# Transformer layer with latent attention, gated convolution branch and output projection

A Trainium2 kernel in Tile, and a series of changes to it. Each change is traced through the code, then its result is given.

Weights are listed in `plan` as numbered units: `load_raw` brings a unit into a `raw` tile (three slots) with a DMA on `nc.sync`, `split_unit` turns it into high and low F32R halves in `whi` and `wlo` (five slots each), and `take` hands the halves to matmuls kept in program order. A Python loop over 16 heads interleaves gates, channel products, scores, softmax and values. In head groups 1 to 3 the first two quarters of the first two heads' channel blocks go through seven products, whose weight sums build up in `set_t` and `set_s(j)`; four of their activation forms are fetched from DRAM by `set_form`. Tags such as `at0` to `at3` have one slot each and serve several tiles in turn. Dependencies between accesses are found by the framework, and `tc.keep_in_program_order` pins further orders.

## The inputs

The reference program's inputs, by name, type and shape:

~~~text
x: float32 [1, 256, 2048]
positions: int32 [1, 256]
pre_norm_g: float32 [2048]
w_in: float32 [2048, 15424]
q_a_norm_g: float32 [512]
w_q_b: float32 [512, 3072]
kv_a_norm_g: float32 [512]
w_kv_b: float32 [512, 4096]
conv_w: float32 [3, 2048]
w_o_mla: float32 [2048, 2048]
w_o_conv: float32 [2048, 2048]
w_out: float32 [2048, 2048]
post_norm_g: float32 [2048]
~~~

## The kernel

This version passes the check below. Parts that the changes do not touch are left out, as marked.

~~~python
import math
from contextlib import ExitStack
import numpy as np
import concourse.bass as bass
import concourse.tile as tile
from concourse import mybir
from concourse._compat import with_exitstack
from concourse.masks import make_causal_mask, make_identity
F32 = mybir.dt.float32
F32R = mybir.dt.float32r
I32 = mybir.dt.int32
AF = mybir.ActivationFunctionType
ALU = mybir.AluOpType
PSUM = bass.MemoryType.PSUM
P = 128
S = 256
NT = S // P
D = 2048
KD = D // P
H = 16
DN = 128
DR = 64
DV = 128
R = 512
KR = R // P
HG = 2
NG = H // HG
HV = 4
NV = H // HV
EPS = 1e-6
SCALE = 1.0 / math.sqrt(DN + DR)
MASKED = -3e38
LOWEST = -3.4e38
UNIT = 2048
LINE = 32
HALF = UNIT // 2
SQ = S // 4
XW = S + R
PV = {}
# ... lines 40 to 46 left out
PV_N = _at
def _two_pi():
    from fractions import Fraction
    return Fraction("6.28318530717958647692528676655900576839433879875021164195")
# ... lines 51 to 61 left out
FINE = _parts_exact(9, 7)
COARSE = _parts_exact(16, 3)
_terms = [(2.0**29 * c, 0, c) for c in FINE] + [(2.0**14 * c, 1, c) for c in FINE]
TERMS = [(w, c) for m, w, c in sorted(_terms, reverse=True) if m > 2.0**-29]
@with_exitstack
def tile_layer(ctx: ExitStack, tc: tile.TileContext, xw, w0, xb, x, pos, pvec, post_g, wc, wz, wcv, wkr, wqk, wqr, wv, cwr, wsq, out):
    nc = tc.nc
    def matmul(*a, **kw):
        return tc.keep_in_program_order(nc.tensor.matmul(*a, **kw))
    const = ctx.enter_context(tc.tile_pool(name="const", bufs=1))
    top = ctx.enter_context(tc.tile_pool(name="top", bufs=1, side="right"))
    ssq = top.tile([P, NT, LINE // 2], F32, name="ssq")
    part = top.tile([P, LINE], F32, name="part")[:, :NT]
    row_s = [top.tile([P, LINE], F32, name=f"fss{t}")[:, :1] for t in range(NT)]
    row_r = [top.tile([P, LINE], F32, name=f"frr{t}")[:, :1] for t in range(NT)]
    ident = top.tile([P, P], F32, name="ident")
    top.tile([P, 184 - P], F32, name="top_pad")
    wpool = ctx.enter_context(tc.tile_pool(name="wpool", bufs=1))
    psum = ctx.enter_context(tc.tile_pool(name="psum", bufs=1, space=PSUM))
    dram = ctx.enter_context(tc.tile_pool(name="dram", bufs=1, space=bass.MemoryType.DRAM))
    plan = []
    def add(ap, width=UNIT):
        plan.append((ap, width))
        return len(plan) - 1
    u_qa = [add(xw[i - 3] if i > 2 else None, 2 * XW) for i in range(KD // 2)]
    u_ckv = [add(wc[k]) for k in range(4)]
    u_kr = add(wkr, HALF)
    u_gate, u_head, u_grp = [[0] * 4 for _ in range(NV)], [[[] for _ in range(4)] for _ in range(H)], {}
    SETS = (1, 2, 3)
    set_unit, set_at = {}, {}
    SLOTS = (
        (("V5", ("q", 2)), ("Q1", "V3"), ("V6",), (("q", 3),)),
        (("V7", "Q2"), (("p", 2),), ("V4",), (("p", 3),)),
    )
    set_raw = {"Q1": ("p", 0), "V3": ("q", 1), "Q2": ("p", 1)}
    made = {h: [] for h in range(H)}
    for h in range(H):
        g, second = divmod(h, HG)
        if g + 1 < NG:
            made[h].append(("a" if second else "r", g + 1))
    first = [("a", 0), ("r", 0), ("v", 0)]
    order = []
    for h in range(H):
        if h % HV == 0:
            order += [("z", 4 * (h // HV) + i) for i in range(3)]
            order += [("v", h // HV)] if h else []
            order += [("z", 4 * (h // HV) + 3)]
        order += (first if h == 0 else []) + [(h, 0), (h, 1), (h, 2)] + made[h] + [(h, 3)]
    for i, j in order:
        if i == "z":
            u_gate[j // 4][j % 4] = add(wz[j // 4, j % 4])
        elif i in ("a", "r", "v"):
            u_grp[i, j] = add({"a": wqk, "r": wqr, "v": wv}[i][j], R if i == "r" else UNIT)
        elif i // 4 in SETS and i % 4 < 2:
            v = i // 4
            block = {"q": wcv[4 * v], "p": wcv[4 * v + 1]}
            for what in SLOTS[i % 4][j]:
                if isinstance(what, tuple):
                    u = add(block[what[0]][what[1]])
                else:
                    src = set_raw.get(what)
                    u = add(block[src[0]][src[1]] if src else None)
                    set_unit[u], set_at[v, what] = (v, what), u
                u_head[i][j].append((what, u))
        else:
            u_head[i][j].append((None, add(wcv[i, j])))
    PART = (0, 2, 1, 3)
    u_first = [add(wsq[0, 0, PART[k]]) for k in range(2)]
    u_d = [[[None] * 4 for n in range(4)] for c in range(4)]
    for n, c in [(n, c) for n in (2, 3) for c in range(4)]:
        for k in range(4):
            u_d[c][n][k] = add(wsq[n, c, k])
    out_order = [(0, 0), (0, 1), (1, 0), (1, 1), (0, 2), (1, 2), (0, 3), (1, 3)]
    out_order += [(2, 2), (2, 1), (2, 3), (3, 1), (3, 2), (3, 3)]
    u_out = {ck: add(wsq[4, ck[0], ck[1]]) for ck in out_order}
    raws, splits, early = {}, {}, {}
    done = {"raw": 0, "split": 0, "end": u_first[1] + 1}
    def made_here(i):
        return i in set_unit and set_unit[i][1] not in set_raw
    def raw_end(i, raw):
        while i < done["end"] and raw > 0:
            raw -= not made_here(i)
# ... lines 144 to 147 left out
    def load_raw(i):
# ... lines 149 to 152 left out
        if t is None:
            t = wpool.tile([P, UNIT], F32, name=f"raw{i}", tag="raw", bufs=3)
        if i == 0:
            pieces = [(S, XW, w0), (XW, 2 * XW, xb[0])]
        elif i in (1, 2):
            pieces = [(j * XW, (j + 1) * XW, xb[2 * i - 1 + j]) for j in range(2)]
        elif i in u_first:
            pieces = []
        else:
            pieces = [(0, w, ap)]
        for a, b, piece in pieces:
            d = nc.sync.dma_start(out=t[:, a:b], in_=piece)
            if i >= u_gate[0][0]:
                tc.keep_in_program_order(d)
        raws[i] = t
        if i == u_qa[5]:
            tc.keep_in_program_order(nc.sync.dma_start(out=tables_pi, in_=pos))
        if i == u_ckv[1]:
            for t in range(NT):
                tc.keep_in_program_order(nc.sync.dma_start(out=x_tok[t], in_=x[:, t, :]))
    def split_unit(i):
# ... lines 174 to 178 left out
        if i == u_kr:
            t = t[:, :w].rearrange("p (k c) -> p k c", k=KD)
            for h in range(2):
                both = wpool.tile([P, HALF], F32R, name=f"whi{i}_{h}", tag="whi", bufs=5)
# ... lines 183 to 188 left out
        if i <= u_qa[-1]:
            hi, lo = (wpool.tile([P, HALF], F32R, name=f"{o}{i}", tag=o, bufs=5) for o in ("whi", "wlo"))
# ... lines 191 to 197 left out
        for h in range(0, w, HALF):
            n = min(HALF, w - h)
            if i == u_out[3, 2]:
                both = spool.tile([P, 2, HALF], F32R, name=f"whl{i}_{h}", tag=LAST[len(last_parts)], bufs=1)
                last_parts.append(both)
                hi, lo = both[:, 0, :], both[:, 1, :]
            else:
                hi = wpool.tile([P, HALF], F32R, name=f"whi{i}_{h}", tag="whi", bufs=5)
                lo = wpool.tile([P, HALF], F32R, name=f"wlo{i}_{h}", tag="wlo", bufs=5)
            split_act(hi[:, :n], lo[:, :n], t[:, h : h + n], i in (u_head[0][1][0][1], *u_first, *u_d[0][2][:2]), i in (u_grp["r", 0], u_grp["v", 0], u_head[0][0][0][1]))
            parts.append((hi, lo))
        splits[i] = parts
        if i in set_unit and set_unit[i][1] == "V3":
            sum_raw(t)
    def ahead(i, raw=3, split=1):
# ... lines 213 to 223 left out
    def take(i):
        ahead(i)
        return pieces(splits.pop(i))
    def pieces(parts):
        def piece(j, n):
            o = j * n
            h, o = o // HALF, o % HALF
            return parts[h][0][:, o : o + n], parts[h][1][:, o : o + n]
        return piece
    def bank(name, tag="mm", bufs=2):
        return psum.tile([P, 512], F32, name=name, tag=tag, bufs=bufs)
# ... lines 235 to 245 left out
    def first_parts(blocks):
        for ps, w, both, first, _ in blocks:
            matmul(ps[:, :], w[0], both, start=first, stop=False)
    def second_parts(blocks):
        for ps, w, both, _, last in blocks:
            matmul(ps[:, :S], w[1], both[:, :S], start=False, stop=last)
# ... lines 252 to 258 left out
    pv = const.tile([P, -(-PV_N // LINE) * LINE + S], F32, name="pv")
    nc.scalar.dma_start(out=pv[:, :], in_=pvec)
    x_first = pv[:, -(-PV_N // LINE) * LINE :]
    def col(name, k=0):
        o, _ = PV[name]
        return pv[:, o + k : o + k + 1]
    const.tile([P, P], F32, name="place")
    mhalf = const.tile([P, 1], F32, name="mhalf")
    nc.gpsimd.memset(mhalf[:, :], -0.5)
    hpi = const.tile([P, 1], F32, name="hpi")
    nc.gpsimd.memset(hpi[:, :], math.pi / 2)
    warm = const.tile([P, 1], F32, name="warm")
# ... lines 271 to 275 left out
    const.tile([P, LINE - 8 + 112 + P], F32, name="const_pad")
    r_x = const.tile([P, S], F32, name="r_x")
    r_both = const.tile([P, LINE], F32, name="r_both")
# ... lines 279 to 281 left out
    hp = main.enter_context(tc.tile_pool(name="hp", bufs=1, reuse_waits="tile"))
    def both_tile(n, i):
        return hp.tile([P, 4, 2 * S], F32R, name=f"{n}_both{i}", tag=f"both{i}", bufs=1)
    class Both:
        def __init__(self, n):
            self.tiles = [both_tile(n, i) for i in range(4)]
        def __getitem__(self, key):
            p, k, s = key
            return self.tiles[k // 4][p, k % 4, s]
    x_both = Both("x")
    fstack = ctx.enter_context(ExitStack())
    fp = fstack.enter_context(tc.tile_pool(name="fp", bufs=1, side="right"))
    def at_tile(name, v, shape=(P, HALF), dt=F32):
        return fp.tile(list(shape), dt, name=name, tag=f"at{v}", bufs=1)
    at_now = [at_tile(f"at_{v}", v) for v in range(3)] + [None]
    def at_t(v):
        return at_now[v][:, :].rearrange("p (t c) -> p t c", t=NT)
    cv_f = fp.tile([P, KD // 2, S], F32, name="cv_f")
    def other_half(name, shape, dt):
        return fp.tile(shape, dt, name=name, tag="other", bufs=1)
    x_half = other_half("x_half", [P, UNIT], F32)
    bstack = ctx.enter_context(ExitStack())
    bp = bstack.enter_context(tc.tile_pool(name="bp", bufs=1, side="right"))
    estack = main.enter_context(ExitStack())
    early_pool = estack.enter_context(tc.tile_pool(name="early_pool", bufs=1))
    lstack = ctx.enter_context(ExitStack())
    lp = lstack.enter_context(tc.tile_pool(name="lp", bufs=1, side="right"))
    qa = lp.tile([P, KR, 2 * S], F32R, name="qa")
    ckv = lp.tile([P, KR, 2 * S], F32R, name="ckv")
    cos_t = bp.tile([P, S], F32, name="cos_t")
    sin_t = bp.tile([P, S], F32, name="sin_t")
    kr = bp.tile([P, 2, S], F32R, name="kr")
    mask = bp.tile([P, 3 * P], F32, name="mask")
# ... lines 315 to 317 left out
    lat_f = {n: at_t(i) for i, n in enumerate(("qa", "ckv"))}
    kr_f, kr_g = at_now[2][:, :S], at_now[2][:, S : 2 * S]
    x_tok = [cv_f[:, :, :].rearrange("p k s -> p (k s)"), x_half[:, :]]
    room = early_pool.tile([P, 3 * HALF], F32, name="room")
    early[u_qa[3]], early[u_qa[4]] = x_tok[0][:, : 2 * XW], x_half[:, : 2 * XW]
    early[u_qa[5]] = room[:, : 2 * XW]
    def temp(name, shape=(P, S), dt=F32, bufs=2, tag=None):
        tag, n = tag or name.rstrip("0123456789_"), shape[-1]
        if n % LINE == 0:
            return bp.tile(list(shape), dt, name=name, tag=tag, bufs=bufs)
        return bp.tile([P, -(-n // LINE) * LINE], dt, name=name, tag=tag, bufs=bufs)[:, :n]
    def turned(src, via, n, far=None, queue=nc.gpsimd):
# ... lines 330 to 332 left out
        if far is None:
            far = dram.tile([P, P * n], F32, name="far", tag=f"far{n}", bufs=4)[:, :]
# ... lines 335 to 339 left out
        def come(dst):
            tc.keep_in_program_order(queue.dma_start(out=dst, in_=far))
        return go, come
    def by_rows(t, n):
        return t.rearrange("p (i k x) -> p k i x", i=4, k=n)
    def quarters(t):
        return t.rearrange("p k (i x) -> p k i x", i=4)
# ... lines 347 to 364 left out
    def inverse_root(r, v):
        tc.keep_in_program_order(
            nc.gpsimd.tensor_tensor(r, v, mhalf[:, :].to_broadcast([P, NT]), op=ALU.pow)
        )
    def input_norm():
# ... lines 370 to 377 left out
        far = dram.tile([NT, S // NT], F32, name="far_r")
# ... lines 379 to 386 left out
    def whole(dst, ps):
        t = temp("half")
        nc.scalar.activation(t[:, :], ps[:, S:], AF.Copy)
        nc.vector.tensor_tensor(dst, ps[:, :S], t[:, :], op=ALU.add)
    def rows(dst):
        tc.keep_in_program_order(nc.vector.tensor_tensor(dst, dst, r_x[:, :], op=ALU.mult))
# ... lines 393 to 401 left out
        def scale(*a, **kw):
            tc.keep_in_program_order(nc.gpsimd.tensor_scalar(*a, **kw))
        def minus(*a):
            tc.keep_in_program_order(nc.gpsimd.tensor_tensor(*a, op=ALU.subtract))
        tc.keep_in_program_order(nc.gpsimd.tensor_copy(y[:, :], pi[:, :]))
        scale(r[:, :], y[:, :], col("freq"), None, op0=ALU.mult)
        def less(r, n, c):
            scale(y[:, :], n[:, :], c, None, op0=ALU.mult)
            minus(r[:, :], r[:, :], y[:, :])
# ... lines 411 to 429 left out
        def copied(dst, src):
            tc.keep_in_program_order(nc.gpsimd.tensor_copy(dst, src))
# ... lines 432 to 462 left out
    def latent_norm(name, pss, then=None):
# ... lines 464 to 472 left out
        far = dram.tile([P, NT * R], F32, name=f"far_{name}")
# ... lines 474 to 520 left out
    def key_rope():
        rows(kr_f)
        rope(kr_f, kr_f, True)
        split_act(kr[:, 0, :], kr[:, 1, :], kr_f)
    def pair(name, shape, bufs=1):
        return [temp(f"{name}_{n}", shape, F32R, bufs, tag=f"{name}_{n}") for n in ("hi", "lo")]
# ... lines 527 to 541 left out
    def group_a(g, together=False):
# ... lines 543 to 545 left out
        q = narrow([f"qn{g}_{j}" for j in range(HG)], w, 0, qa, ({}, {}) if g else (cv2, cv2))
        in_set = h // 4 in SETS and h % 4 < 2
        kws = (cv2, cv2) if in_set else ({"tag": "y", "bufs": 1}, {"tag": "st", "bufs": 1})
        keys = lambda: narrow([f"kn{g}_{j}" for j in range(HG)], w, HG, ckv, kws)
# ... lines 550 to 571 left out
    def group_v(v):
        vv = pair("vv", (P, NT, HV * DV))
        w = take(u_grp["v", v])
        for t in range(NT):
            ps = bank(f"vv{v}_{t}", **({"tag": "cv", "bufs": 2} if v else {}))
            for k in range(KR):
                c = [ckv[:, k, o + t * P : o + (t + 1) * P] for o in (0, S)]
                product(ps[:, :], c, w(k, HV * DV), k == 0, k == KR - 1)
            split_act(vv[0][:, t, :], vv[1][:, t, :], ps[:, :], v == 0)
        groups["v", v] = vv
        yield
    def make(i, j, *more):
        return {"a": group_a, "r": group_r, "v": group_v}[i](j, *more)
    def finish_all(*steps):
        for g in steps:
            for _ in g:
                pass
    def scores(h):
        (qn, kn), qr = groups["a", h // HG], groups["r", h // HG]
        j = h % HG
        sc = bank(f"sc{h}", tag="st", bufs=1)
        wide_sc = bank(f"sw{h}", **({"tag": "y", "bufs": 1} if h and h % HV == 0 else {}))
        t0, t1 = slice(0, P), slice(P, S)
        mm = matmul
# ... lines 596 to 604 left out
    def softmax(h, sc, wide_sc, behind):
# ... lines 606 to 609 left out
        for dst, src in ((half, sc[:, P:S]), (wide_half, wide_sc[:, S:])):
            now = nc.scalar.activation(dst[:, :], src, AF.Copy)
            if behind:
                tc.keep_in_program_order(now)
        mx, sm, rs = temp("mx", (P, NT)), temp("sm", (P, NT)), temp("rs", (P, NT))
        nb = temp("nb", (P, NT))
# ... lines 616 to 641 left out
    def values(h, pt):
        vv = groups["v", h // HV]
        j = h % HV
        o = bank(f"o{h}", tag="o", bufs=1)
        vs = slice(j * DV, (j + 1) * DV)
# ... lines 647 to 652 left out
        mm(both[:, :, P:], vv[0][:, 1, vs], pt[:, :, S:], start=False, stop=True)
        at = at_t(h // HV).rearrange("p t (i k x) -> p t i k x", i=4, k=HV)[:, :, :, j, :]
        f = temp("f")
        whole(f[:, :], o)
        nc.vector.tensor_tensor(at, f[:, :].rearrange("p (t i x) -> p t i x", t=NT, i=4), at, op=ALU.mult)
    far_cv, far_m = (
        [dram.tile([P, NT * 512], F32, name=f"far_{n}{g}") for g in range(4)] for n in ("cv", "m")
    )
    z_ps = {}
    def quarter(pss, w, i, first=(0, 0), ts=range(NT), **kw):
        for t in ts:
            for k4 in range(4):
                k = 4 * i + k4
                a = [x_both[:, k, o + t * P : o + (t + 1) * P] for o in (0, S)]
                product(pss[t][:, :], a, w(k4, 512), first[t] is not None and k == 4 * first[t], k == KD - 1, **(kw if first[t] is None else {}))
    def gates(v, i):
        if i == 0:
            z_ps["now"] = [bank(f"z{v}_{t}") for t in range(NT)]
        quarter(z_ps["now"], take(u_gate[v][i]), i)
    def gates_done(v):
        if v > 1:
            at_now[v] = at_tile(f"at_new{v}", v)
        for t in range(NT):
            ps, g, r = z_ps["now"][t], at_t(v)[:, t, :], r_col[:, t : t + 1]
            now = nc.scalar.activation(g, ps[:, :], AF.Silu, scale=r)
            if v == 0:
                tc.keep_in_program_order(now)
    def gates_turn(v, t):
        g = at_t(v)[:, t, :]
# ... lines 682 to 685 left out
    def cv_t(j, t):
        return cv_slots[:, j % 2, t, :]
    cv_ps = {}
    def channels(h, i):
        if h // 4 in SETS and h % 4 < 2:
            for what, u in u_head[h][i]:
                set_step(h // 4, what, take(u))
            return
        if i == 0:
            cv_ps["now"] = [bank(f"cv{h}_{t}", tag="cv", bufs=2) for t in range(NT)]
        quarter(cv_ps["now"], take(u_head[h][i][0][1]), i)
        if h == H - 2 and i in (0, 2):
            u = u_first[i // 2]
            tc.keep_in_program_order(nc.sync.dma_start(out=early[u][:, :], in_=plan[u][0]))
        if i == 3:
            if h == H - 1:
                ahead(u_first[0])
                split_branch(2)
            channels_done(*divmod(h, 4))
    set_ps, set_res, set_part = {}, {}, {}
    set_t = room[:, :UNIT]
    spare = {}
    def set_s(j):
        if j not in spare:
            spare[j] = at_tile(f"set_s{j}", (2, 0, 1)[j - 1])
        return [room[:, UNIT:], spare[j][:, :]]
    def set_load(j):
        tc.keep_in_program_order(nc.sync.dma_start(out=set_t, in_=wcv[4 * j + 1, 0]))
        for i, part in enumerate(set_s(j)):
            tc.keep_in_program_order(nc.sync.dma_start(out=part, in_=wcv[4 * j, 0][:, i * HALF : (i + 1) * HALF]))
    def set_add(dst, src):
        tc.keep_in_program_order(nc.gpsimd.dma_start(out=dst, in_=src, accum_op=ALU.add))
    def set_add_t(j):
        set_add(set_t, wcv[4 * j, 0])
    def set_add_s(j, i):
        set_add(set_s(j)[i], wcv[4 * j, 1][:, i * HALF : (i + 1) * HALF])
    def form_slot(n):
        if n == "3":
            return set_part["3"][:, :, :, :]
        if "now" not in set_part:
            set_part["now"] = other_half("set_forms", [P, 2, 4, 2, P], F32R)
        return set_part["now"][:, n == "6"]
    def set_form(n, at=None):
        if at is not None:
            set_part["3"] = at_tile(f"form3_{at}", at, (P, 4, 2, P), F32R)
        tc.keep_in_program_order(
            nc.sync.dma_start(
                out=form_slot(n).rearrange("p k j c -> p (k j c)").bitcast(F32), in_=far_form[n][:, : 8 * P]
            )
        )
    def split_sum(j, name):
        halves = set_s(j) if name == "V7" else [set_t[:, :HALF], set_t[:, HALF:]]
        parts = []
        for h, half in enumerate(halves):
            hi = wpool.tile([P, HALF], F32R, name=f"chi{j}_{name}_{h}", tag="whi", bufs=5)
            lo = wpool.tile([P, HALF], F32R, name=f"clo{j}_{name}_{h}", tag="wlo", bufs=5)
            split_act(hi[:, :], lo[:, :], half)
            parts.append((hi, lo))
        if name == "V6":
            set_add(set_t, wcv[4 * j + 1, 1])
        return parts
    def sum_raw(t):
        nc.vector.tensor_tensor(set_t, set_t, t[:, :], op=ALU.add)
    SET_BANK = {"X": ("x", 1), "Y": ("y", 1), "Z": ("cv", 2), "W": ("cv", 2)}
    def set_bank(j, b):
        if (j, b) not in set_ps:
            tag, bufs = SET_BANK[b]
            set_ps[j, b] = bank(f"set{j}_{b}", tag=tag, bufs=bufs)
        return set_ps[j, b]
    def set_product(j, f, b, w):
        first = (j, b) not in set_ps
        ps = set_bank(j, b)
        for k in range(4):
            if f in ("5", "3", "6", "7"):
                a = [form_slot(f)[:, k, i, :] for i in range(2)]
            else:
                i, t = {"11": (0, 0), "12": (1, 0), "22": (1, 1)}[f]
                a = [x_both[:, 4 * i + k, o + t * P : o + (t + 1) * P] for o in (0, S)]
            product(ps[:, :], a, w(k, 512), first and k == 0, k == 3, **({} if first else {"skip_group_check": True}))
    def set_copy(j, name, b, dst):
        set_res[j, name] = dst
        nc.scalar.activation(dst, set_ps[j, b][:, :], AF.Copy)
    def set_join(dst, a, b, op):
        nc.vector.tensor_tensor(dst, a, b, op=op)
    def set_step(j, what, w):
        if what == "Q1":
            set_product(j, "11", "X", w)
            set_copy(j, "a", "X", temp("cg", (P, 512), bufs=1)[:, :])
        elif what == "V5":
            set_product(j, "5", "Z", w)
            set_copy(j, "c", "Z", cv_t(j, 1))
            set_form("7")
        elif what == "V6":
            set_product(j, "6", "X", w)
            set_copy(j, "b", "X", cv_t(j, 0))
        elif what == "V3":
            set_product(j, "3", "Z", w)
        elif what == "V7":
            set_product(j, "7", "X", w)
            c = set_res[j, "c"]
            set_join(c, c, set_ps[j, "X"][:, :], ALU.subtract)
            set_join(c, set_ps[j, "W"][:, :], c, ALU.add)
# ... lines 788 to 804 left out
    def channels_done(j, n):
        for t in range(NT):
            ps, r = cv_ps["now"][t], r_col[:, t : t + 1]
            w, u = cv_w[:, t, :], cv_t(j, t)
            if n == 0:
# ... lines 810 to 826 left out
        def bring(dst, src):
            tc.keep_in_program_order(nc.gpsimd.dma_start(out=dst, in_=src))
        def tap(d):
            cw = temp("cw", (P, 512), bufs=2)
            bring(cw[:, :], cwr[2 - d : 3 - d, 512 * j : 512 * (j + 1)].to_broadcast([P, 512]))
            return cw
        def join(dst, a, b, op):
            tc.keep_in_program_order(nc.vector.tensor_tensor(dst, a, b, op=op))
# ... lines 835 to 859 left out
    cv_w = bp.tile([P, NT, 512], F32, name="cv_w")
    KH = KD // 2
    FORMS = ("11", "5", "6", "7", "22", "3", "12")
    far_form = {n: dram.tile([P, KH * 2 * P], F32, name=f"far_form{n}") for n in FORMS}
    def make_forms():
        kq = 2
        keep = tc.keep_in_program_order
        area = room[:, :HALF].rearrange("p (i k s) -> p i k s", i=2, k=kq)
        sums_2 = [room[:, HALF + i * S : HALF + (i + 1) * S].rearrange("p (k c) -> p k c", k=kq) for i in range(2)]
        size = kq * 2 * P
        n_form = 0
        for c in range(KH // kq):
            for i in range(2):
                hi, lo = (
                    x_both.tiles[c // 2 * 2 + i][:, c % 2 * kq : c % 2 * kq + kq, o : o + S].bitcast(F32) for o in (0, S)
                )
                keep(nc.vector.tensor_tensor(area[:, i], hi, lo, op=ALU.add))
            yield
# ... lines 878 to 911 left out
    def arrive():
        coming.pop(0)()
    def score(h, later=False):
        made_here = scores(h)
        def rest():
            ps_by_head[h], come = made_here(later)
            coming.append(come)
        return rest if later else rest()
    def form_step(h, i):
# ... lines 921 to 923 left out
        j = h // 4 + 1
        if h % 4 == 3 and j in SETS:
            if i == 0:
                set_load(j)
            elif i == 1:
                set_add_t(j)
            else:
                set_form("5")
                if j == SETS[0]:
                    set_form("6")
                if j != 2:
                    set_form("3", 3 if j == 1 else 0)
    far_at = {v: dram.tile([P, HALF], F32, name=f"far_at{v}") for v in (0, 1)}
    m_raw = []
    def turned_unit(far, both, first, tag=None, queue=nc.sync):
        box = []
        def load():
            name = f"turned_{both.name}{first}"
            if tag:
                t = spool.tile([P, UNIT], F32, name=name, tag=tag, bufs=1)
            else:
                t = wpool.tile([P, UNIT], F32, name=name, tag="raw", bufs=3)
# ... lines 946 to 957 left out
    def split_turned(src, both, t, keep=False):
        ts, lo = slice(t * P, (t + 1) * P), slice(t * P + S, (t + 1) * P + S)
        split_act(quarters(both[:, :, ts]), quarters(both[:, :, lo]), by_rows(src, 4), keep)
    class Late(list):
        def __init__(self, name, make):
            list.__init__(self, [None] * 4)
            self.name, self.make = name, make
        def __getitem__(self, i):
            if list.__getitem__(self, i) is None:
                self[i] = self.make(i)
            return list.__getitem__(self, i)
    at_b, cv_b = (Late(n, lambda i, n=n: both_tile(n, i)) for n in ("at", "cv"))
    def split_branch(i):
        for t in range(NT):
            split_turned(at_t(i)[:, t, :], at_b[i], t, True)
    cv_u = [u for a, b in ((0, 2), (2, 4)) for u in turned_unit(far_cv[a:b], cv_b, a)]
    for h in range(H):
        v, at = divmod(h, HV)
        if h == H - 2:
            estack.close()
            lstack.close()
            mstack = ctx.enter_context(ExitStack())
            fleft = main.enter_context(tc.tile_pool(name="fleft", bufs=1, reuse_waits="tile"))
            form["11"] = fleft.tile([P, KH, 2, P], F32R, name="form_11", tag="f11", bufs=1)
            for u in range(2):
                early[u_first[u]] = sums["rt", u] = fleft.tile([P, UNIT], F32, name=f"first_rt{u}", tag=f"rt{u}", bufs=1)
            mvp = mstack.enter_context(tc.tile_pool(name="mvp", bufs=1))
            tap = taps(3, (1, 0), [[mvp.tile([P, 512], F32, name=f"mv_{d}") for d in (1, 2)], None])
            next(tap)
        if at == 0:
            for i in range(4):
# ... lines 989 to 1005 left out
                elif v and i == 3:
                    next(tap)
                if v in SETS and i in (1, 3):
                    set_add_s(v, i // 2)
            if not v:
# ... lines 1011 to 1020 left out
        if h in (6, 10):
            tc.keep_in_program_order(nc.sync.dma_start(out=far_at[h // 4 - 1][:, :], in_=at_now[h // 4 - 1][:, :]))
        if h == H - 2:
            for i in range(2):
                at_now[i] = at_tile(f"at_back{i}", i)
                tc.keep_in_program_order(nc.sync.dma_start(out=at_now[i][:, :], in_=far_at[i][:, :]))
        channels(h, 0)
        form_step(h, 0)
# ... lines 1029 to 1053 left out
        if h == H - 1:
            split_branch(1)
            bring_form("11")
        steps = [make(*i, *([at == 3] if i[0] == "a" else [])) for i in made[h]]
        if at:
            steps.append(values(h - 1, pt))
# ... lines 1060 to 1099 left out
    wides = right.enter_context(tc.tile_pool(name="wides", bufs=1, side="right", reuse_waits="tile"))
    spool = right.enter_context(tc.tile_pool(name="spool", bufs=1, side="right", reuse_waits="tile"))
    LAST = ("f5", "f6")
    last_parts = []
    def form_tile(pool, n):
        return pool.tile([P, KH, 2, P], F32R, name=f"form_{n}", tag=f"f{n}", bufs=1)
    def sum_tile(name, tag, u):
        pool = fleft if tag == "rt" else spool
        return pool.tile([P, UNIT], F32, name=name, tag=f"{tag}{u}", bufs=1)
    def first_sums(tag):
        for u in range(2):
            sums[tag, u] = sum_tile(f"first_{tag}{u}", tag, u)
# ... lines 1112 to 1118 left out
    def wide(name, tag, bufs=1):
        return wides.tile([P, 512], F32, name=name, tag=tag, bufs=bufs)
    kept = {}
    def keep(key, t):
        kept[key] = dram.tile([P, 512], F32, name="kept_" + "_".join(map(str, key)))
        tc.keep_in_program_order(nc.sync.dma_start(out=kept[key][:, :], in_=t[:, :]))
    def again(key, t):
        tc.keep_in_program_order(nc.gpsimd.dma_start(out=t[:, :], in_=kept[key][:, :]))
    seq, pending, now = [], {}, [0]
    def later(n, fn):
        pending.setdefault(now[0] + n, []).append(fn)
    def unit(load=None, split=None, mm=None, after=None):
        seq.append([load, split, mm, after])
    blocks_begun = [0]
    def plain_banks(name):
        odd = blocks_begun[0] % 2
        blocks_begun[0] += 1
        return [bank(f"{name}_{t}", **({"tag": "xy"[t], "bufs": 1} if odd else {})) for t in range(NT)]
    def plain(i, pss, both, kk, after=None):
        def load():
            if done["raw"] <= i:
                load_raw(i)
                done["raw"] += 1
# ... lines 1142 to 1157 left out
    def block(c, n, both, afters, last):
        pss = []
        out = []
        for kk in range(4):
            plain(u_d[c][n][kk], pss, both, kk, (lambda: last(pss)) if kk == 3 else afters.get(kk))
            out.append(seq.pop())
        return out
    met = {}
    def meet(c, t, combine):
        met[c, t] = met.get((c, t), 0) + 1
        if met[c, t] == 2:
            combine(c, t)
    def branch_block(c, both, n, combine):
        sums_of[n, c] = []
        def last(pss):
            for t in range(NT):
                sums_of[n, c].append(pss[t])
                meet((n, c), t, combine)
# ... lines 1176 to 1198 left out
    def paired(i, n, c, combine):
# ... lines 1200 to 1206 left out
        def add_by_transfer(dst, b, k):
            tc.keep_in_program_order(nc.gpsimd.dma_start(out=dst[:, :], in_=wsq[n, c + b, PART[k]], accum_op=ALU.add))
        def split(name, u, src, plus, then):
            def go():
                if i == 0 and name == "Q1":
                    raw[src] = sums.pop(("rt", u))
                    return pieces(splits.pop(u_first[u]))
                t = raw[src]
                if plus:
                    nc.vector.tensor_tensor(t[:, :], t[:, :], raw[plus][:, :], op=ALU.add)
                out = []
                for h in range(2):
                    hi = wpool.tile([P, HALF], F32R, name=f"shi{i}_{name}{u}_{h}", tag="whi", bufs=5)
                    lo = wpool.tile([P, HALF], F32R, name=f"slo{i}_{name}{u}_{h}", tag="wlo", bufs=5)
# ... lines 1221 to 1247 left out
        def copy(name, b):
            res[name] = gate_tile(name)
            tc.keep_in_program_order(nc.scalar.activation(res[name][:, :], banks[b][:, :], AF.Copy))
        def join(name, a, b, op):
            nc.vector.tensor_tensor(res[name][:, :], a[:, :], b[:, :], op=op)
# ... lines 1253 to 1257 left out
        def done_c():
            join("c", res["c"], banks["X"], ALU.subtract)
            later(1, lambda: gate("c", 1, 1))
        def done_x():
            res["d"] = gate_tile("d")
            gate("d", 0, 1, banks["X"])
        def done_z():
            join("b", banks["Z"], res["b"], ALU.subtract)
            later(1, lambda: gate("b", 1, 0))
        def done_y():
            join("a", res["a"], banks["Y"], ALU.add)
            later(1, lambda: gate("a", 0, 0))
        by_transfer = i == 2
        items = [
            ("Q1", (0, 0), None, None, "11", "X", True, False, lambda: copy("a", "X")),
            ("V5", (0, 0), (1, 0), (1, 1), "5", "Z", True, False, lambda: later(1, lambda: copy("c", "Z"))),
            ("V6", (0, 0), (1, 2), (0, 0) if by_transfer else None, "6", "X", False, False, lambda: copy("b", "X")),
            ("V7", (1, 0), None, None, "7", "X", False, False, done_c),
            ("V3", (1, 2), None, None, "3", "Z", False, True, done_z),
            ("V4", (0, 0), None if by_transfer else (0, 2), None, "22", "X", False, True, done_x),
            ("Q2", (0, 2), None, None, "12", "Y", True, True, done_y),
        ]
        out = {}
        for name, (nb, k), p, then, f, b, first, last, after in items:
            out[name] = [
                [
                    None,
                    split(name, u, (nb, k + u), p and (p[0], p[1] + u), then and ((1 if name == "V5" else 0), then[0] if name == "V6" else 1)),
                    mm(b, f, u, first, last), after if u else None,
                ]
# ... lines 1288 to 1291 left out
    ORDER = ("Q1", "V5", "V6", "V7", "V3", "V4", "Q2")
    def interleave(s, after):
        for name in ORDER:
            seq.extend(s[name])
            seq.extend(after.get(name, []))
# ... lines 1297 to 1300 left out
    M_TAGS = ("f7", "f3", "f22", "f12")
    m_b = Late("m", lambda i: spool.tile([P, 4, 2 * S], F32R, name=f"m_both{i}", tag=M_TAGS[i], bufs=1))
    m_load = [turned_unit(far_m[a:b], m_b, a, tag, nc.gpsimd) for a, b, tag in ((0, 2, "rc0"), (2, 3, "rc1"), (3, 4, "rb1"))]
    interleave(s0, {
        "Q1": p[0], "V5": p[1][:1], "V6": p[1][1:2], "V7": p[1][2:3], "Q2": p[1][3:] + p[2][:1],
    })
    interleave(s1, {"Q1": p[2][1:2], "V5": p[2][2:3], "V6": p[2][3:], "V7": p[3][:1], "V3": p[3][1:2], "V4": p[3][2:3], "Q2": p[3][3:]})
    interleave(s2, {
        "Q1": cv_u[:1] + v[0][:1] + cv_u[1:2] + v[0][1:2], "V5": cv_u[2:3] + v[0][2:3] + cv_u[3:], "V6": v[0][3:],
        "V7": v[1][:1], "V3": v[1][1:2], "V4": v[1][2:3], "Q2": v[1][3:] + v[2][:2],
    })
    interleave(s3, {"V5": v[2][2:3], "V6": v[2][3:], "V7": v[3][:1], "V3": v[3][1:2], "V4": v[3][2:3], "Q2": v[3][3:]})
    def also(u, fn):
        old = u[3]
        u[3] = lambda: (old and old(), fn())
    also(s3["V7"][1], m_load[0][0][0])
    also(s3["V4"][0], m_load[0][0][1])
    also(s3["V4"][1], m_load[0][1][1])
    def first_fetches(order):
        wanted.extend(order)
        for _ in range(min(3, len(order))):
            fetch()
    also(s2["V6"][1], lambda: first_fetches([(0, 1), (0, 0), (1, 0), (1, 1)]))
    also(s3["V6"][1], lambda: first_fetches([(2, 1), (2, 0)]))
    def last_fetches():
        area = spool.tile([P, UNIT], F32, name="m3_area", tag="f6", bufs=1)
# ... lines 1327 to 1340 left out
    AHEAD = 8
    for i, q in enumerate(sets):
        for name, b, k, tag, freed in (
            ("Q1", 0, 0, "rt", "V4"), ("V5", 1, 0, "rb", "Q2"), ("V6", 1, 2, "rc", "V3"),
            ("Q2" if i == 2 else "V4", 0, 2, "rb", "V7"),
        ):
            for u in range(2):
                if i == 0 and name == "Q1":
                    continue
                need = at_split(q[name][u])
                by = q if freed == "V7" else sets[i - 1] if i else None
                free = max(at_split(by[freed][u]) + 1, need - AHEAD) if by else -1
                loads.append((min(need, at_split(q["V5"][1]) + 1) if free < 0 else need, free, q["load"](b, k + u, tag)))
    for name, n in (("V5", "5"), ("V6", "6"), ("V7", "7"), ("V3", "3"), ("V4", "22"), ("Q2", "12")):
        need = pos[id(s0[name][0])]
        loads.append((need - 1, need - AHEAD, lambda n=n: bring_form(n)))
# ... lines 1357 to 1359 left out
    for j in range(-1, len(seq)):
# ... lines 1361 to 1364 left out
        while ns < min(j + 3, len(seq)):
            ready[ns] = seq[ns][1]()
            ns += 1
        now[0] = j
        while j + 3 - (done["split"] - u_out[0, 0]) > len(seq) and done["split"] < u_out[0, 0] + 2:
            split_unit(done["split"])
# ... lines 1371 to 1395 left out
    set_t = spool.tile([P, UNIT], F32, name="set_t", tag="rb0", bufs=1)
    def load_t():
        tc.keep_in_program_order(nc.sync.dma_start(out=set_t[:, :], in_=wsq[4, 3, 0]))
    set_forms, set_res, set_ps, kept_raw = {}, {}, {}, {}
    def add_to(dst, c, k):
        tc.keep_in_program_order(nc.gpsimd.dma_start(out=dst[:, :], in_=wsq[4, c, k], accum_op=ALU.add))
    def split_set(name, src):
        parts = []
        for h in range(2):
            hi = wpool.tile([P, HALF], F32R, name=f"ohi_{name}_{h}", tag="whi", bufs=5)
            lo = wpool.tile([P, HALF], F32R, name=f"olo_{name}_{h}", tag="wlo", bufs=5)
# ... lines 1407 to 1417 left out
    def set_areas():
        raw = m_raw[0]
        return [raw[:, 512 * i : 512 * (i + 1)] for i in range(4)]
    def form_sum(o, a, b, op):
        tc.keep_in_program_order(nc.vector.tensor_tensor(o, a, b, op=op))
    def form_split(n, src):
        if n in ("5", "7"):
            set_forms["57"] = set_forms.get("57") or spool.tile([P, 2, 4, 2, P], F32R, name="m_form57", tag="rc1", bufs=1)
            f = set_forms["57"][:, "57".index(n)]
        else:
            set_forms["63"] = set_forms.get("63") or spool.tile([P, 2, 4, 2, P], F32R, name="m_form63", tag="rb1", bufs=1)
# ... lines 1429 to 1437 left out
    def make_63():
# ... lines 1439 to 1442 left out
        form_split("3", a12)
    def set_form(f, k):
        if f in set_forms:
            return set_forms[f][:, k, 0, :], set_forms[f][:, k, 1, :]
        i, t = {"11": (0, 0), "12": (1, 0), "22": (1, 1)}[f]
        return [m_b[i][:, k, o + t * P : o + (t + 1) * P] for o in (0, S)]
    BANKS = {"X": ("st", 1), "Y": ("o", 1), "Z": ("cv", 2), "W": ("cv", 2)}
    def set_bank(b):
        if b not in set_ps:
            set_ps[b] = bank(f"out_{b}", tag=BANKS[b][0], bufs=BANKS[b][1])
        return set_ps[b]
    def set_product(f, b, w, first):
        products(
            [(set_bank(b)[:, :], set_form(f, k), w(k, 512), first and k == 0, k == 3) for k in range(4)],
            **({} if first else {"skip_group_check": True}),
        )
    def set_copy(name, b):
        set_res[name] = wide(f"o_{name}", name)
        tc.keep_in_program_order(nc.scalar.activation(set_res[name][:, :], set_ps[b][:, :], AF.Copy))
    def set_join(name, a, b, op):
        nc.vector.tensor_tensor(set_res[name][:, :], a[:, :], b[:, :], op=op)
    pss = [plain_banks(f"out{c}") for c in range(2)]
    def out_block(c, t, ps):
        cs = slice(512 * c, 512 * c + 512)
        junk = op.tile([P, 512], F32, name=f"junk{c}_{t}", tag="junk", bufs=2)
# ... lines 1468 to 1484 left out
    def store(t, a, b, src):
        tc.keep_in_program_order(nc.sync.dma_start(out=out[t * P : (t + 1) * P, a:b], in_=src))
# ... lines 1487 to 1491 left out
    def finish_by_two(t, ps):
# ... lines 1493 to 1497 left out
        dg = op.tile([P, P], F32, name="dg")
        tc.keep_in_program_order(nc.scalar.activation(dg[:, :], ident[:, :], AF.Copy, scale=rr[:, 0:1]))
        o = op.tile([P, 512], F32, name="o_fin")
# ... lines 1501 to 1518 left out
        def mm(w):
            set_bank("W")
            out_products([set_ps["Z"], set_ps["W"]], w, kk, (1,), first=kk == 2, last=kk == 3)
            out_products([set_ps["Z"], set_ps["W"]], w, kk, (0,), last=kk == 3, skip_group_check=True)
        return lambda: split_plan(u_out[2, kk]), mm, after
    def set_step(f, b, split, first=False, after=None):
        return split, lambda w: set_product(f, b, w, first), after
    def add_raw(c, k):
        form_sum(set_t[:, :], set_t[:, :], kept_raw.pop((c, k))[:, :], ALU.add)
    def chain(name, plus=None, then=None):
        def go():
            if plus:
                add_raw(*plus)
            w = split_set(name, set_t)
            if then:
                add_to(set_t, *then)
            return w
        return go
    def split_keep(c, k):
        def go():
            kept_raw[c, k] = raws[u_out[c, k]]
            return split_plan(u_out[c, k])
        return go
# ... lines 1542 to 1546 left out
        def mm(ws):
            for kk, w in zip((2, 3), ws):
                out_products([set_ps[b]] * NT, w, kk, (t,), last=kk == 3, skip_group_check=True)
        return go, mm, after
    def blocks_done(c):
        for t in range(NT):
            out_block(c, t, pss[c][t])
    def load_x():
        tc.keep_in_program_order(nc.sync.dma_start(out=xr[:, :, :], in_=x))
    def load_7():
        tc.keep_in_program_order(nc.sync.dma_start(out=set_7[:, :], in_=wsq[4, 2, 0]))
# ... lines 1558 to 1563 left out
    def done_3():
        set_join("b", set_ps["Z"], set_res["b"], ALU.subtract)
        out_block(2, 0, set_res["b"])
    def done_first():
        set_join("a", set_ps["Y"], set_res["a"], ALU.add)
        out_block(3, 0, set_res["a"])
        finish(0)
    def done_last():
        finish_by_two(1, out_block(3, 1, set_ps["X"]))
    steps = [
        pair_step(0, 0), pair_step(0, 1, load_t), pair_step(1, 0), pair_step(1, 1),
        pair_step(0, 2), pair_step(1, 2, make_57),
        set_step("11", "X", chain("Q1", None, (2, 0)), True, lambda: (set_copy("a", "X"), make_63())),
        pair_step(0, 3, lambda: (load_7(), blocks_done(0))),
        pair_step(1, 3, lambda: blocks_done(1)),
        set_step("5", "Z", chain("V5"), True, lambda: (set_copy("c", "Z"), add_to(set_7, 2, 1))),
        col_step(2), set_step("3", "Z", split_keep(2, 1)), col_step(3, load_x),
        set_step("6", "X", chain("V6", (2, 1)), False, lambda: (set_copy("b", "X"), done_3())),
# ... lines 1582 to 1589 left out
    for j, (_, mm, after) in enumerate(steps):
# ... lines 1591 to 1594 left out
        if j == 4:
            main.close()
            op = ctx.enter_context(tc.tile_pool(name="op", bufs=1))
            xr = op.tile([P, NT, D], F32, name="xr")
            og = op.tile([P, NT, D], F32, name="og")
            gb = op.tile([P, D], F32, name="gb")
            set_7 = op.tile([P, UNIT], F32, name="set_7")
# ... lines 1602 to 1611 left out
def _feat(v):
    return v.reshape(-1, P).T
def kernel(x, positions, pre_norm_g, w_in, q_a_norm_g, w_q_b, kv_a_norm_g, w_kv_b,
# ... lines 1615 to 1628 left out
    def grouped(w):
        w = _cols(np.ascontiguousarray(w).reshape(R, -1)).reshape(NG, -1, P, R)
        return np.ascontiguousarray(w.transpose(0, 2, 1, 3)).reshape(NG, P, -1)
# ... lines 1632 to 1636 left out
    cols = {
        "pre_g": _feat(arr(pre_norm_g)), "q_g": _feat(arr(q_a_norm_g)), "kv_g": _feat(arr(kv_a_norm_g)),
        "freq": np.tile(freq, 4)[:, None],
# ... lines 1640 to 1670 left out
    for name, a in arrays.items():
        ins[f"{name}_dram"] = a
        args.append(
            nc.dram_tensor(f"{name}_dram", a.shape, mybir.dt.from_np(a.dtype), kind="ExternalInput").ap()
        )
    args.append(nc.dram_tensor("out_dram", (S, D), F32, kind="ExternalOutput").ap())
# ... lines 1677 to 1681 left out
~~~

## The check

Each version is built for the chip and then run in the instruction-level simulator with its race detector on. The run must end, and the outputs must be finite and agree with the reference within bounds. A version can fail by a data race (a PSUM bank conflict among them), a semaphore race, a deadlock, NaN or inf, wrong values, a read of memory that it has not written, or a refusal by the build. The simulator fills memory that was never written with NaN and refuses most reads of bytes that still belong to an earlier tile. Tile gives a tile its slot at its first write; tiles of one tag take their slots in the order in which the code first writes them, while other ready work may be reordered; a deadlock over slots is found when the kernel is built.

## Change 1, to the kernel above

~~~diff
--- before.py
+++ after.py
@@ -106,7 +106,12 @@
             order += [("z", 4 * (h // HV) + i) for i in range(3)]
             order += [("v", h // HV)] if h else []
             order += [("z", 4 * (h // HV) + 3)]
-        order += (first if h == 0 else []) + [(h, 0), (h, 1), (h, 2)] + made[h] + [(h, 3)]
+        head = [(h, i) for i in range(4)]
+        if h // HV in SETS and h % HV == 1:
+            head[2:2] = made[h]
+        else:
+            head[3:3] = made[h]
+        order += (first if h == 0 else []) + head
     for i, j in order:
         if i == "z":
             u_gate[j // 4][j % 4] = add(wz[j // 4, j % 4])
@@ -134,6 +139,7 @@
     out_order = [(0, 0), (0, 1), (1, 0), (1, 1), (0, 2), (1, 2), (0, 3), (1, 3)]
     out_order += [(2, 2), (2, 1), (2, 3), (3, 1), (3, 2), (3, 3)]
     u_out = {ck: add(wsq[4, ck[0], ck[1]]) for ck in out_order}
+    first_kept = {u_head[0][1][0][1], *u_first, *u_d[0][2][:2]}
     raws, splits, early = {}, {}, {}
     done = {"raw": 0, "split": 0, "end": u_first[1] + 1}
     def made_here(i):
@@ -162,7 +168,7 @@
             pieces = [(0, w, ap)]
         for a, b, piece in pieces:
             d = nc.sync.dma_start(out=t[:, a:b], in_=piece)
-            if i >= u_gate[0][0]:
+            if i >= u_head[2][0][0][1]:
                 tc.keep_in_program_order(d)
         raws[i] = t
         if i == u_qa[5]:
~~~

The change places the `made[h]` units before the third channel step in the second head of each set, pins raw loads only from `u_head[2][0][0][1]` on, and adds an unused `first_kept`. Two things are to be checked: whether the plan order matches the order in which `take` consumes those units, and whether the unpinned loads get their `raw` slots without a cycle of waits.

`add` numbers units in list order, `u_head` and `u_grp` keep those numbers, and `take` ends in `splits.pop(i)`, so each consumer gets its own unit. For heads 5, 9 and 13 the list becomes V7, Q2, p2, `a`, V4, p3. V4 is planned with `None` and has no raw load, so the raw sequence Q2, p2, `a`, p3 is unchanged and only two splits trade places. V4's split reads `set_t`, whose last addition stands in `split_sum` for V6 one head earlier; `a` comes from `wqk`. If `a` is held while V4 is consumed, they take 2 + 2 of five slots in `whi` and in `wlo`, and neither product needs the other's tiles.

Loads from `u_gate[0][0]` up to `u_head[2][0][0][1]` lose their pin. Each fills a tile of tag `raw`, first written in code order, so each waits for the split of the same earlier tile as before. Unpinning takes edges out of the wait graph and adds none. `first_kept` is read nowhere. Both places hold.

Verdict: it passes the check.

Result: the version passed the check.

## Change 2, to the kernel above

~~~diff
--- before.py
+++ after.py
@@ -90,7 +90,7 @@
     SETS = (1, 2, 3)
     set_unit, set_at = {}, {}
     SLOTS = (
-        (("V5", ("q", 2)), ("Q1", "V3"), ("V6",), (("q", 3),)),
+        (("V5", "Q1"), (("q", 2),), ("V6",), ("V3", ("q", 3))),
         (("V7", "Q2"), (("p", 2),), ("V4",), (("p", 3),)),
     )
     set_raw = {"Q1": ("p", 0), "V3": ("q", 1), "Q2": ("p", 1)}
@@ -162,7 +162,7 @@
             pieces = [(0, w, ap)]
         for a, b, piece in pieces:
             d = nc.sync.dma_start(out=t[:, a:b], in_=piece)
-            if i >= u_gate[0][0]:
+            if i >= u_first[0]:
                 tc.keep_in_program_order(d)
         raws[i] = t
         if i == u_qa[5]:
~~~

The change reorders the first head's steps in `SLOTS`, putting `V3` after `V6`, and pins raw loads only from `u_first[0]` on. Two things are to be checked: whether `set_t` holds the sum that `V6` needs when `split_sum` reads it, and whether the unpinned loads into `raw` slots form no cycle of waits with the DMAs still kept in program order.

`set_load` puts `wcv[4 * j + 1, 0]` (p0) into `set_t`, and `set_add_t` adds `wcv[4 * j, 0]` (q0), so V5 splits p0 + q0. The next term, q1, arrives through `sum_raw(t)`, which `split_unit` calls only for the unit named V3. One counter, `done["split"]`, walks the plan. In the kernel it starts from the plan reads V5, q2, Q1, V3, V6, so V6 splits p0 + q0 + q1.

The plan now reads V5, Q1, q2, V6, an `r` unit, V3, q3. `channels(h, 2)` takes V6, and V3 has a higher number and is taken at `i = 3`. `split_sum(j, "V6")` therefore reads p0 + q0, one term short. It then adds p1, and V3 adds q1, so V4 still sees all four terms. The short operand enters bank X through `set_product(j, "6", "X", w)` in heads 4, 8 and 12 and passes into `b` and `c`.

The unpinned loads fill `raw` slots in code order and lose edges only, so no circle of waits arises. The program ends with wrong channel values.

Verdict: it gives wrong values.

Result: the version gave wrong values.

~~~text
output 0 (1, 256, 2048): relative error 1.276e-01 (under 2e-2 is asked for); farthest at (0, 239, 1541): 6.079919815063477 for 1.4701354503631592
~~~

## Change 3, to the kernel above

~~~diff
--- before.py
+++ after.py
@@ -757,7 +757,7 @@
         ps = set_bank(j, b)
         for k in range(4):
             if f in ("5", "3", "6", "7"):
-                a = [form_slot(f)[:, k, i, :] for i in range(2)]
+                a = [set_part["now"][:, f in ("6", "7"), k, i, :] for i in range(2)]
             else:
                 i, t = {"11": (0, 0), "12": (1, 0), "22": (1, 1)}[f]
                 a = [x_both[:, 4 * i + k, o + t * P : o + (t + 1) * P] for o in (0, S)]
@@ -774,10 +774,12 @@
         elif what == "V5":
             set_product(j, "5", "Z", w)
             set_copy(j, "c", "Z", cv_t(j, 1))
-            set_form("7")
+            set_form("3", 0)
         elif what == "V6":
             set_product(j, "6", "X", w)
             set_copy(j, "b", "X", cv_t(j, 0))
+            set_form("7", 1)
+            set_add(set_t, wcv[4 * j + 1, 1])
         elif what == "V3":
             set_product(j, "3", "Z", w)
         elif what == "V7":
~~~

The change makes `set_product` read four forms from `set_part["now"]`, fetches form "3" after `V5` and form "7" after `V6`, and issues a `set_add` there. Two things are to be checked: whether each slice of `set_part["now"]` that `set_product` reads holds the form named by `f`, and whether `set_t` holds exactly the sum `V4` needs when it is split.

`set_form` writes through `form_slot`: form "3" goes to `set_part["3"]`, and form "7" to slice 0 of `set_part["now"]`, because `n == "6"` is false. `set_product` now reads "3" from slice 0, which holds form 5, and "7" from slice 1, which holds form 6. Those operands are wrong.

`split_sum` already issues `set_add(set_t, wcv[4 * j + 1, 1])` for V6, and the V6 step issues it again, so V4 would count that block twice. Both are faults of value, which the build does not show.

Slots are settled earlier, when the kernel is built. V5 of set 1 stands in head 4, where `set_form("3", 0)` makes a tile in tag `at0`, `bufs=1`. The slot belongs to `at_0`, which is still read at head 6 by the store to `far_at[h // 4 - 1]`. Fetch and store are both `nc.sync` DMAs inside `tc.keep_in_program_order`, so the store stands behind the fetch. The fetch waits for the only slot, the slot for the store, and the store for the fetch.

Verdict: it deadlocks.

Result: the version deadlocked.

~~~text
DeadlockException: Deadlock detected!
Tile form3_0_2341 (needed by I-2342, InstDMACopy from kernel.py::732) is waiting for a slot of tag 'at0' of pool 'fp' (bufs=1); all of that tag's slots are held by at_0_109.
If the tiles on a line above must be live at the same time, raise bufs= for their tag or give some of them another tag.
  line 1679, in kernel: with tile.TileContext(nc, schedule_with_timeline_sim=True) as tc:
~~~

## Change 4, to the kernel above

~~~diff
--- before.py
+++ after.py
@@ -293,7 +293,7 @@
     fp = fstack.enter_context(tc.tile_pool(name="fp", bufs=1, side="right"))
     def at_tile(name, v, shape=(P, HALF), dt=F32):
         return fp.tile(list(shape), dt, name=name, tag=f"at{v}", bufs=1)
-    at_now = [at_tile(f"at_{v}", v) for v in range(3)] + [None]
+    at_now = [at_tile(f"at_{v}", v) for v in range(NV)]
     def at_t(v):
         return at_now[v][:, :].rearrange("p (t c) -> p t c", t=NT)
     cv_f = fp.tile([P, KD // 2, S], F32, name="cv_f")
@@ -670,8 +670,6 @@
             z_ps["now"] = [bank(f"z{v}_{t}") for t in range(NT)]
         quarter(z_ps["now"], take(u_gate[v][i]), i)
     def gates_done(v):
-        if v > 1:
-            at_now[v] = at_tile(f"at_new{v}", v)
         for t in range(NT):
             ps, g, r = z_ps["now"][t], at_t(v)[:, t, :], r_col[:, t : t + 1]
             now = nc.scalar.activation(g, ps[:, :], AF.Silu, scale=r)
~~~

The change creates all four `at_now` tiles at the start and drops the new tiles that `gates_done` made for later groups. Two things are to be checked: whether `at_now[2]` can keep its `at2` slot between `kr_f` and `gates_done(2)` alongside `set_s(1)`, and whether `at_now[3]` gets the `at3` slot only once the form "3" tile there is finished.

`kr_f` and `kr_g` are slices of `at_now[2]`, so `at_2` takes the one slot of tag `at2` early. Without the rebinding, `gates_done(2)` writes the same tile in head 8, and `values` for heads 8 to 11 and `split_branch(2)` use it afterwards, so its slot is held through all of them. `set_s(1)` makes its tile in the same tag, and `set_load(1)` writes it from `form_step` in head 3.

That load waits for `at_2` to be released. The release waits for the Silu activation of `gates_done(2)`, which reads banks filled by the matmuls of `gates(2, i)`. The wrapper `matmul` keeps program order, so those matmuls stand behind V7's product in head 5. V7's halves are split from `set_s(1)`, the tile whose load is waiting. The circle is closed over one slot.

In tag `at3`, `at_3` is first written by `gates_done(3)` in head 12. `form3_3` is written in head 3 and last read by V3 in head 8, so that slot is free in time. The deadlock is at `at2` alone.

Verdict: it deadlocks.

Result: the version deadlocked.

~~~text
DeadlockException: Deadlock detected!
Tile set_s1_1850 (needed by I-1852, InstDMACopy from kernel.py::713) is waiting for a slot of tag 'at2' of pool 'fp' (bufs=1); all of that tag's slots are held by at_2_111.
If the tiles on a line above must be live at the same time, raise bufs= for their tag or give some of them another tag.
  line 1675, in kernel: with tile.TileContext(nc, schedule_with_timeline_sim=True) as tc:
~~~

## Change 5, to the kernel above

~~~diff
--- before.py
+++ after.py
@@ -771,10 +771,10 @@
         if what == "Q1":
             set_product(j, "11", "X", w)
             set_copy(j, "a", "X", temp("cg", (P, 512), bufs=1)[:, :])
+            set_form("7")
         elif what == "V5":
             set_product(j, "5", "Z", w)
             set_copy(j, "c", "Z", cv_t(j, 1))
-            set_form("7")
         elif what == "V6":
             set_product(j, "6", "X", w)
             set_copy(j, "b", "X", cv_t(j, 0))
@@ -868,6 +868,7 @@
         sums_2 = [room[:, HALF + i * S : HALF + (i + 1) * S].rearrange("p (k c) -> p k c", k=kq) for i in range(2)]
         size = kq * 2 * P
         n_form = 0
+        set_part["3"] = at_tile("form3_first", 3, (P, 4, 2, P), F32R)
         for c in range(KH // kq):
             for i in range(2):
                 hi, lo = (
~~~

The change moves the fetch of form "7" from the `V5` step to the `Q1` step and binds `set_part["3"]` to a new `at3` tile in `make_forms`. Two things are to be checked: whether form "7" replaces form "5" only after `V5` reads it and before `V7` starts, and whether `form3_first` leaves the `at3` slot and `V3`'s operand to `form3_3`.

`form_slot` gives forms "5" and "7" the same slice 0 of `set_part["now"]`, and "6" slice 1. In `SLOTS` the first head runs V5, q2 at `i = 0` and Q1, V3 at `i = 1`; V7 opens the second head. The fetch in the Q1 step thus stands after V5's matmuls in the code, and the framework makes the overwrite wait for their reads. V5's product stands before Q1's in the kept matmul order and needs nothing from form "7". V7's product follows in the next head and waits for the fetched data. The next `set_form("5")` stands two heads after V7.

The line in `make_forms` only calls `at_tile`, and a slot is given at the first write. `set_form("3", 3 if j == 1 else 0)` binds `set_part["3"]` anew before its DMA writes through `form_slot`, so `form3_first` is never written and `at3` stays free for `form3_3`. The binding stands ahead of the loop that makes the forms, and `set_form("5")` in head 3 already reads `far_form`, so it cannot displace `form3_3`. V3 reads the fetched tile.

Verdict: it passes the check.

Result: the version passed the check.
